# A change to a kernel

A Trainium2 kernel in raw Bass. Each change is traced through the code before it is run; then its result is given, and at the end why.

## The inputs

From the reference program:

~~~python
D_MODEL = 1024
BATCH = 1
SEQ = 512
DEPTH = 2
N_MIXERS = 2
RMS_EPS = 1e-6
L2_EPS = 1e-6
GDN_HEADS = 8
GDN_DK = 128
GDN_DV = 128
GDN_CONV = 4
GDN_CHUNK = 64
GDN_QK_WIDTH = GDN_HEADS * GDN_DK
GDN_V_WIDTH = GDN_HEADS * GDN_DV
GDN_IN_WIDTH = 2 * GDN_QK_WIDTH + 2 * GDN_V_WIDTH + 2 * GDN_HEADS
DIL_GROUPS = ((128, 1), (512, 4), (2048, 16))
N_DIL_GROUPS = 3
DIL_HEADS_PER_GROUP = 8
DIL_HEAD_DIM = 64
DIL_TOTAL_HEADS = N_DIL_GROUPS * DIL_HEADS_PER_GROUP
DIL_IN_WIDTH = 3 * DIL_TOTAL_HEADS * DIL_HEAD_DIM
DIL_OUT_WIDTH = DIL_HEADS_PER_GROUP * DIL_HEAD_DIM
ALIBI_MAX_BIAS = 8.0
FFN_HIDDEN = -(-8 * D_MODEL // (3 * 256)) * 256
GRID_W = 64
CTX_LEN = 256
HEAD_DIM = 64
NA_HEADS = 6
NA_WIN_R = 8
NA_WIN_C = 16
SG_GROUPS = 4
SG_CHUNK = 128
GQA_Q_HEADS = 6
GQA_KV_HEADS = 2
Q_BLOCK = 128
ROPE_THETA = 10000.0
D_A = NA_HEADS * HEAD_DIM
D_B = SG_GROUPS * HEAD_DIM
D_C = GQA_Q_HEADS * HEAD_DIM
D_MIX = D_A + D_B + D_C
D_KV_C = GQA_KV_HEADS * HEAD_DIM
N_MOD = 6
def setup_inputs(seed=0):
    out = dict(first_inputs(seed))
    for name, value in second_inputs(seed + 1).items():
        if name != "x":
            out[name + "_2"] = value
    return out
def setup_inputs(seed=0):
    import zlib
    import numpy as np
    out = dict(_drawn_inputs(seed))
    spreads = {}
    factors = {'norm_mix': 4.924,
     'norm_ffn': 4.906,
     'gdn_norm_w': 8.0,
     'dil_q_norm': 8.0,
     'dil_k_norm': 8.0,
     'b_mod_2': 3.411,
     'rpb_2': 40.598,
     'b_s_2': 31.312,
     'g_sgu_2': 31.084,
     'g_q_2': 8.0,
     'g_k_2': 8.0,
     'g_out_2': 8.0}
    for name, (base, spread) in spreads.items():
        noise = np.random.default_rng([zlib.crc32(name.encode()), seed]).standard_normal(out[name].shape)
        drawn = base * np.exp(spread * noise) if base else spread * noise
        out[name] = jnp.asarray(drawn.astype(out[name].dtype))
    for name, factor in factors.items():
        out[name] = (out[name] * factor).astype(out[name].dtype)
    return out
~~~

## The kernel

This version passes the check below. Parts that the changes do not touch are left out, as marked.

~~~python
from contextlib import ExitStack
import numpy as np
import concourse.bass as bass
from concourse import mybir
F32 = mybir.dt.float32
F32R = mybir.dt.float32r
ALU = mybir.AluOpType
ACT = mybir.ActivationFunctionType
AX = mybir.AxisListType.X
S, LC, D = 512, 256, 1024
FF = 2816
ALPHA = 4.0 ** 0.25
EPS = 1e-6
BIG = 1e30
NS = 3
UN = 33792
C_NMIX, C_NFFN, C_GNW, C_CONV, C_DQ, C_DK, C_ALOG, C_DT = 0, 16, 32, 33, 129, 130, 131, 132
C_C, C_BMOD, C_GQ, C_GK, C_GOUT, C_LN, C_BS = 133, 149, 245, 247, 249, 265, 329
NCOL = 337
K_ID, K_ONE, K_BONE, K_EPS, K_RES = 0, 128, 256, 384, 392
K_GDN = K_RES
N_GDN = 7 * 128 + 128 + 512
K_DIL = K_GDN + N_GDN
N_DIL = 1280
K_NA = K_DIL + N_DIL
N_NA = 64 + 1024 + 128 + 128
NK = K_NA + N_NA
# ... lines 28 to 68 left out
class Engine:
    def __init__(self, sem):
        self.sem, self.n, self.queue, self.seen = sem, 0, [], {}
    def wait(self, *after):
        for t in after:
            if t is None:
                continue
            if isinstance(t, list):
                self.wait(*t)
            elif self.seen.get(id(t[0]), 0) < t[1]:
                self.seen[id(t[0])] = t[1]
                self.queue.append((None, t[0], t[1]))
    def __call__(self, fn, *after):
        self.wait(*after)
        self.n += 1
        self.queue.append((fn, self.sem, 1))
        return (self.sem, self.n)
    def quiet(self, fn, *after):
        self.wait(*after)
        self.queue.append((fn, None, 0))
    def dma(self, fn, lane, *after):
        self.wait(*after)
        lane[1] += 16
        self.queue.append((fn, lane[0], 16))
        return (lane[0], lane[1])
    def emit(self, eng):
        for fn, sem, n in self.queue:
            if fn is None:
                eng.wait_ge(sem, n)
            elif sem is None:
                fn(eng)
            else:
                fn(eng).then_inc(sem, n)
class Pair:
    def __init__(self, x, y):
        self.x, self.y = x, y
    def __getitem__(self, i):
        return (self.x, self.y)[i[1] // 4][i[0], i[1] % 4, i[2]]
class Banks:
    def __init__(self, tiles):
        self.tiles, self.free, self.i = tiles, [None] * len(tiles), 0
    def take(self):
        b = self.i % len(self.tiles)
        self.i += 1
        return b, self.tiles[b], self.free[b]
    def done(self, b, token):
        self.free[b] = token
def build(nc, a, out, stop=None, dump=None):
    ctx = ExitStack()
    with ctx:
        def sb(name, shape):
            return ctx.enter_context(nc.sbuf_tensor(name, shape, F32))
        def sem(name):
            return ctx.enter_context(nc.semaphore(name))
        def view(v, shape):
            if len(shape) == 2:
                v = v.rearrange("p (a b) -> p a b", a=shape[0])
            elif len(shape) == 3:
                v = v.rearrange("p (a b c) -> p a b c", a=shape[0], b=shape[1])
            return v
        X = sb("X", [128, 8, S])
        KC = sb("KC", [128, K_RES])
        COL = sb("COL", [128, NCOL])
        MODS = [sb(f"MOD{l}", [128, 48, 2]) for l in range(2)]
        SCT = sb("SCT", [128, 8, 2])
        AC = sb("AC", [128, 32])
        SQ = [sb(f"SQ{i}", [128, 512]) for i in range(2)]
        RR = [sb(f"RR{i}", [128, 512]) for i in range(2)]
        at = -(-nc.sbuf_base // 64) * 64
        ring, ring_lo = ([view(nc.alloc_sbuf_tensor_at(f"ring{n}{i}", [128, 4096], ty, offset=at + 16384 * i)[:, :],
                               (8, 512)) for i in range(NS)] for n, ty in (("", F32), ("lo", F32R)))
        at += 16384 * NS
        U = nc.alloc_sbuf_tensor_at("U", [128, UN], F32, offset=at)
        H = U[:, 0:4096].rearrange("p (a b) -> p a b", a=8)
        psum = [ctx.enter_context(nc.psum_tensor(f"ps{i}", [128, 512], F32))[:, :] for i in range(8)]
        PE, DV, AC_, PO, SP = (Engine(sem(n)) for n in ("s_pe", "s_dve", "s_act", "s_pool", "s_sp"))
        AE = AC_
        wl = [[sem(f"w{i}"), 0] for i in range(NS)]
        misc = {}
        def lane(name):
            if name not in misc:
                misc[name] = [sem("d_" + name), 0]
            return misc[name]
        B = Banks(psum)
        ident = KC[:, K_ID:K_ID + 128]
# ... lines 154 to 156 left out
        def col(n):
            return COL[:, n:n + 1]
        def arena(off, *shape):
            off += 4096
            assert off + int(np.prod(shape)) <= UN
            return view(U[:, off:off + int(np.prod(shape))], shape)
        def last():
            return [(e.sem, e.n) for e in (PE, DV, AE, PO) if e.n]
        def fence():
            t = last()
            for e in (DV, AE, PO):
                e.wait(t)
            return t
        slot_free = [None] * NS
        slot_n = [0]
        def weights(*parts):
            i = slot_n[0] % NS
            slot_n[0] += 1
            SP.wait(slot_free[i])
            for view, src in parts:
                t = SP.dma(lambda e, v=view(ring[i]), s=src: e.dma_start(v, s), wl[i])
            return i, ring[i], t
        def wtile(src, k, n):
            return weights((lambda r: r[:, 0:k, 0:n], src.rearrange("(k p) n -> p k n", p=128)))
        def mm(bank, groups, *after):
            PE.wait(*after)
            n = len(groups)
            t = None
            for g, (o, prs) in enumerate(groups):
                for i, (l, r, *tok) in enumerate(prs):
                    PE.wait(*tok)
                    f = (lambda e, o=o, l=l, r=r, st=(i == 0), sp=(i == len(prs) - 1):
                         e.matmul(o, l, r, start=st, stop=sp))
                    if g == n - 1 and i == len(prs) - 1:
                        t = PE(f)
                    else:
                        PE.quiet(f)
            return t
        def tp(outs, *after):
            PE.wait(*after)
            t = None
            for o, i in outs:
                k = i.shape[0]
                f = lambda e, o=o, i=i, k=k: e.transpose(o, i, ident[0:k, 0:k])
                t = PE(f) if i is outs[-1][1] else PE.quiet(f)
            return t
        table = [None]
        def act(o, i, fn, *after, **kw):
            if fn in (ACT.Exp, ACT.Ln) and table[0] != "log":
                AE.quiet(lambda e: e.preload_act_table_set("natural_log_exp_and_others"))
                table[0] = "log"
            elif fn in (ACT.Silu, ACT.Gelu_apprx_tanh, ACT.Sigmoid):
                table[0] = "other"
            return AE(lambda e: e.activation(o, i, fn, **kw), *after)
        def tt(o, x, y, op, *after, e=None):
            return (e or DV)(lambda q: q.tensor_tensor(o, x, y, op), *after)
        def ts(o, x, s1, s2, o0, o1, *after, e=None):
            if s2 is None:
                return (e or DV)(lambda q: q.tensor_scalar(o, x, s1, None, o0), *after)
            return (e or DV)(lambda q: q.tensor_scalar(o, x, s1, s2, o0, o1), *after)
        def stt(o, x, s, y, o0, o1, *after):
            return DV(lambda q: q.scalar_tensor_tensor(o, x, s, y, o0, o1), *after)
        def cp(o, x, *after):
            return DV(lambda q: q.tensor_copy(o, x), *after)
        M, A_ = ALU.mult, ALU.add
        sqf, rrf = [None, None], [None, None]
        cnt = {"sq": 0, "rr": 0}
        def sq_of(src, n, *after):
            i = cnt["sq"] % 2
            cnt["sq"] += 1
            t = act(SQ[i][:, 0:n], src, ACT.Square, sqf[i], *after)
            return i, SQ[i][:, 0:n], t
        def rstd(ps, bank, n, scale, eps, t):
            i = cnt["rr"] % 2
            cnt["rr"] += 1
            r = RR[i][:, 0:n]
            t = act(r, ps, ACT.Ln, t, rrf[i], scale=scale, bias=eps)
            B.done(bank, t)
            t = act(r, r, ACT.Exp, t, scale=-0.5)
            return i, r, t
        def sumsq(srcs, n, mat, *after):
            b, ps, fr = B.take()
            PE.wait(fr)
            for k, s in enumerate(srcs):
                i, q, t = sq_of(s, n, *after)
                f = (lambda e, q=q, k=k: e.matmul(ps[:, 0:n], mat, q, start=(k == 0),
                                                  stop=(k == len(srcs) - 1)))
                t = PE(f, t)
                sqf[i] = t
            return b, ps[:, 0:n], t
        def rms(x, h, w, *after):
            b, ps, t = sumsq([x[:, k, :] for k in range(8)], S, ones, *after)
            i, r, t = rstd(ps, b, S, 1.0 / D, e1, t)
            hold = last()
            for k in range(8):
                t = stt(h[:, k, :], x[:, k, :], col(w + k), r, M, M, t, hold)
            rrf[i] = t
            return t
        def layernorm(streams, eps, mid=None, each=None):
            hold = last()
            bank, toks, read = [], [], []
            for x, h, n, g, b_, after in streams:
                bk, ps, fr = B.take()
                t = mm(bk, [(ps[:, 0:n], [(ones, x[:, k, :]) for k in range(8)])], fr, after)
                bank.append((bk, ps, t))
            for (x, h, n, g, b_, _), (bk, ps, t) in zip(streams, bank):
                toks.append([stt(h[:, k, :], ps[:, 0:n], -1.0 / D, x[:, k, :], M, A_, t, hold) for k in range(8)])
                B.done(bk, toks[-1][-1])
                read.append(toks[-1][-1])
            bank = []
            for s, (x, h, n, g, b_, _) in enumerate(streams):
                b, ps, fr = B.take()
                PE.wait(fr)
                for k in range(8):
                    i, q, tq = sq_of(h[:, k, :], n, toks[s][k])
                    t = PE(lambda e, q=q, k=k, o=ps[:, 0:n]: e.matmul(o, ones, q, start=(k == 0), stop=(k == 7)), tq)
                    sqf[i] = t
                bank.append((b, ps, t))
            if mid:
                mid()
            out_, late = [], []
            for s, ((x, h, n, g, b_, _), (b, ps, t)) in enumerate(zip(streams, bank)):
                i, r, t = rstd(ps[:, 0:n], b, n, 1.0 / D, eps, t)
                out_.append([])
                for k in range(8):
                    tk = tt(h[:, k, :], h[:, k, :], r, M, t)
                    rrf[i] = tk
                    to = act(h[:, k, :], h[:, k, :], ACT.Identity, tk, scale=g(k), bias=b_(k))
                    late.append((s, k, to))
                    if not each:
                        out_[-1].append(to)
                while each and late:
                    out_[s].append(each(*late.pop(0)))
            return out_, read
        def linear(w, kt, streams, evac, *after):
            n = w.shape[1]
            PE.wait(*after)
            late = []
            for c in range(0, n, 512):
                m = min(512, n - c)
                si, sl, tw = wtile(w[:, c:c + m], kt, m)
                for j in range(m // 128):
                    for s, (h, nt) in enumerate(streams):
                        if h is None:
                            continue
                        b, ps, fr = B.take()
                        t = mm(b, [(ps[:, 0:nt], [(sl[:, k, j * 128:(j + 1) * 128], h[:, k, :])
                                                  for k in range(kt)])], fr, tw)
                        if late:
                            late.pop()()
                        late.append(lambda b=b, j=c // 128 + j, s=s, o=ps[:, 0:nt], t=t: B.done(b, evac(j, s, o, t)))
                slot_free[si] = t
            late.pop()()
        def linear_tok(w, streams, evac, *after):
            n = w.shape[1]
            PE.wait(*after)
            si, sl, tw = wtile(w, 8, n)
            for s, (h, nt) in enumerate(streams):
                for q in range(nt // 128):
                    b, ps, fr = B.take()
                    t = mm(b, [(ps[:, 0:n], [(h[:, k, q * 128:(q + 1) * 128], sl[:, k, 0:n])
                                             for k in range(8)])], fr, tw)
                    B.done(b, evac(q, s, ps[:, 0:n], t))
            slot_free[si] = t
        named = {}
        def ru(off, n):
            if (off, n) not in named:
                named[off, n] = nc.alloc_sbuf_tensor_at(f"R{off}_{n}", [128, n], F32R, offset=at + 4 * off)[:, :]
            return named[off, n]
        def split(hi, lo, src, *after, e=None):
            t = (e or PO)(lambda q: q.tensor_copy(hi, src), *after)
            return tt(lo, src, hi, ALU.subtract, t)
        def split_act(hi, lo, src, *after):
            t = act(hi, src, ACT.Copy, *after)
            return tt(lo, src, hi, ALU.subtract, t)
        def three(ws, xs, ks, tk=None):
            out = []
            for k in ks:
                t = tk[k] if tk else None
                out += [(ws(0, k), xs(0, k), t), (ws(0, k), xs(1, k), t), (ws(1, k), xs(0, k), t)]
            return out
        def parts(off, hi_off, kt, n, tiles, *after):
            hi, lo = view(ru(hi_off, kt * n), (kt, n)), view(ru(off, kt * n), (kt, n))
            src = view(U[:, off:off + kt * n], (kt, n))
            tk = [(split_act if k % 2 else split)(hi[:, k, :], lo[:, k, :], src[:, k, :], tiles and tiles[k], *after)
                  for k in range(kt)]
            return hi, lo, n, tk
        WH, whf = [None] * 3, [None] * 3
        def wh_at(off, *after):
            for i in range(3):
                WH[i] = ru(off + 1024 * i, 1024)
                whf[i] = list(after)
            cnt["wh"] = 0
        def piece(si, tw, sel, shape):
            i = cnt["wh"] % 3
            cnt["wh"] += 1
            n = int(np.prod(shape))
            hi, lo = view(WH[i][:, 0:n], shape), sel(ring_lo[si])
            t = act(hi, sel(ring[si]), ACT.Copy, tw, whf[i])
            return i, (hi, lo), tt(lo, sel(ring[si]), hi, ALU.subtract, t)
        class Products:
            def __init__(self, plan, kt, evac):
                self.plan, self.kt, self.evac = plan, kt, evac
                self.todo = [(g, j) for g, (_, st) in enumerate(plan) for j in range(len(st))]
                self.slot, self.ready = {}, {}
            def prep(self, n):
                if n < len(self.todo) and n not in self.ready:
                    g, j = self.todo[n]
                    if j == 0:
                        self.slot[g] = self.plan[g][0]()
                    si, _, tw = self.slot[g]
                    self.ready[n] = piece(si, tw, lambda r: r[:, 0:self.kt, j * 128:(j + 1) * 128], (self.kt, 128))
            def run(self, after, then=None):
                PE.wait(*after)
                self.prep(0)
                self.prep(1)
# ... lines 373 to 391 left out
                late.pop()()
        def linear3(w, kt, streams, evac):
            return Products([(lambda c=c: wtile(w[:, c:min(c + 512, w.shape[1])], kt, min(512, w.shape[1] - c)),
                              [streams] * (min(512, w.shape[1] - c) // 128)) for c in range(0, w.shape[1], 512)],
                            kt, evac)
        class linear_tok3:
            def __init__(self, w, streams, evac):
                self.w, self.streams, self.evac, self.ready = w, streams, evac, {}
            def prep(self, c):
                if c < 4 and c not in self.ready:
                    n = self.w.shape[1]
                    if c == 0:
                        self.slot = wtile(self.w, 8, n)
                    self.ready[c] = piece(self.slot[0], self.slot[2], lambda r: r[:, 2 * c:2 * c + 2, 0:n], (2, n))
            def run(self, after, then=None):
                n = self.w.shape[1]
                PE.wait(*after)
                self.prep(0)
                self.prep(1)
                tiles = [(s, q, x) + B.take() for s, x in enumerate(self.streams) for q in range(x[2] // 128)]
                for c in range(4):
# ... lines 413 to 416 left out
                    for m, (s, q, x, b, ps, fr) in enumerate(tiles):
                        PE.wait(fr, tp_)
                        for k in range(2):
                            PE.wait(x[3][2 * c + k])
                            for u, (p, r) in enumerate(((0, 0), (1, 0), (0, 1))):
                                f = (lambda e, o=ps[:, 0:n], l=x[p][:, 2 * c + k, q * 128:(q + 1) * 128],
# ... lines 423 to 432 left out
        def chain(calls, *after):
            for n, c in enumerate(calls):
                c.run(after if n == 0 else (), calls[n + 1] if n + 1 < len(calls) else None)
        HR = [[view(ru(o, 4096), (8, S)) for o in (0, 4096)],
              [view(ru(o, 2048), (8, LC)) for o in (8192, 10240)]]
        WR = [[ru(12288 + 4096 * i + 2048 * p, 2048) for p in range(2)] for i in range(3)]
        GR_ = [[[view(ru(24576 + 2048 * b + 1024 * p, 1024), (2, S)) for p in range(2)] for b in range(2)],
               [[view(ru(28672 + 1024 * b + 512 * p, 512), (2, LC)) for p in range(2)] for b in range(2)]]
        HT = [view(U[:, 24576:28672], (8, S)), view(U[:, 28672:30720], (8, LC))]
        TG = [U[:, 30720 + 512 * i:31232 + 512 * i] for i in range(2)]
        def to_parts(s, k, t):
            return (split_act if k % 2 else split)(HR[s][0][:, k, :], HR[s][1][:, k, :], HT[s][:, k, :], t)
        def ffn(wi, wo, ns, evac, prelude):
            tw = [None] * 3
            wfree = [None] * 3
# ... lines 448 to 452 left out
            def w_in(c):
                si, sl, t = weights(
                    (lambda r: r[:, :, 0:256], wi[:, c * 256:(c + 1) * 256].rearrange("(k p) n -> p k n", p=128)),
                    (lambda r: r[:, :, 256:512],
                     wi[:, FF + c * 256:FF + (c + 1) * 256].rearrange("(k p) n -> p k n", p=128)))
                for p in range(2):
                    hi, lo = (view(z, (8, 256)) for z in WR[p])
                    tw[p] = split_act(hi, lo, sl[:, :, p * 256:(p + 1) * 256], t, wfree[p])
                slot_free[si] = [tw[0], tw[1]]
            def w_out(c):
                if c % 2 == 0:
                    k = min(4, 22 - 2 * c)
                    outs["w"] = weights((lambda r: r.rearrange("p a b -> p (a b)")[:, 0:1024 * k].rearrange(
                        "p (k n) -> p k n", k=k), wo[256 * c:256 * c + 128 * k, :].rearrange("(k p) n -> p k n", p=128)))
                si, sl, t = outs["w"]
                src = sl.rearrange("p a b -> p (a b)")[:, 2048 * (c % 2):2048 * (c % 2) + 2048]
                hi, lo = WR[2]
                tw[2] = split_act(hi, lo, src, t, wfree[2])
                slot_free[si] = tw[2]
# ... lines 472 to 531 left out
        def attention(jobs, Lb, Pb, ready, hooks={}):
            state, turned = [], []
            def scores(n):
                segs, _, _, note = jobs[n]
                tn = note() if note else None
                L = Lb[n % 2]
# ... lines 538 to 560 left out
            def turn(n):
                te, width = state[n]
                L, P = Lb[n % 2], Pb[n % 2]
# ... lines 564 to 579 left out
            def values(n):
                _, vals, o, _ = jobs[n]
                P = Pb[n % 2]
# ... lines 583 to 609 left out
            def half(g):
                si, sl, tw = w[0]
                b, ps, fr = B.take()
                t = mm(b, [(ps[0:2, :], [(SCT[:, k, :], sl[:, k, :]) for k in range(4 * g, 4 * g + 4)])], fr, tw, tsc)
                return si, b, ps[0:2, :], t
            def first():
                w.append(wtile(a["w_mod"][l][:, c * 512:(c + 1) * 512], 8, 512))
                si, b, ps, t = half(0)
                B.done(b, cp(MR[0], ps, t, mrf[0]))
# ... lines 619 to 631 left out
                    z = MODS[l][:, 4 * c:4 * c + 4, :]
                    t = ts(z, z, 1.0, None, A_, None, t)
            return first, second
        def finish(*after, src=None):
            AE.wait(*after)
            t = AE.dma(lambda e: e.dma_start(out, (src or X)[:, :, :]), lane("out"))
            AE.wait(t)
        tk0 = AE.dma(lambda e: e.dma_start(KC[:, :], a["kc"][:, 0:K_RES]), lane("kc"))
        tcol = AE.dma(lambda e: e.dma_start(COL[:, :], a["cols"]), lane("col"))
        tx = AE.dma(lambda e: e.dma_start(X[:, :, :], a["x"]), lane("x"))
        boot = [tk0, tcol, tx]
        for e in (PE, DV, AE, PO):
            e.wait(boot)
        tsc = act(SCT[:, :, :], COL[:, C_C:C_C + 16].rearrange("p (k s) -> p k s", s=2), ACT.Silu)
        GM = arena(0, 8, 128)
# ... lines 647 to 650 left out
        GC = arena(o_, 4, 8); o_ += 32
        BT = arena(o_, 4, 8); o_ += 32
        EG = arena(o_, 4, 8); o_ += 32
        KB = arena(o_, 4, 8); o_ += 32
        GL = arena(o_, 4, 8); o_ += 32
        TL = arena(o_, 4, 8); o_ += 32
        CD = arena(o_, 4, 8); o_ += 32
        NE = arena(o_, 8); o_ += 8
        bufs = [o_ + 2048 * n for n in range(10)]
        SO = o_ + 20480
# ... lines 661 to 666 left out
        si, sl, tw = weights((lambda r: r[:, :, 0:16],
                              wg[:, 4096:4112].rearrange("(k p) n -> p k n", p=128)))
        ba, pa, fa = B.take()
        bb, pb, fb = B.take()
        ta = mm(ba, [(pa[0:8, :], [(sl[:, k, 0:8], H[:, k, :]) for k in range(8)])], fa, tw, th)
        tb = mm(bb, [(pb[0:8, :], [(sl[:, k, 8:16], H[:, k, :]) for k in range(8)])], fb)
        slot_free[si] = tb
        hr = parts(0, 4096 + SO + 2048, 8, S, None, tb)
        hs = [hr]
        rg, rb = (r[0:8, :] for r in rows)
        dt = COL[0:8, C_DT:C_DT + 1]
        t1 = act(NE[0:8, 0:1], COL[0:8, C_ALOG:C_ALOG + 1], ACT.Exp)
# ... lines 679 to 689 left out
        b, ps, fr = B.take()
# ... lines 691 to 699 left out
        def conv(j, dst, ps, t):
            i = cnt.setdefault("cv", 0) % 2
            cnt["cv"] += 1
            c = cv[i]
            w = C_CONV + 4 * j
            fr = cvf[i]
            t0 = PO(lambda e, c=c: e.memset(c[:, 0:3], 0.0), fr, tgr, hold)
            tc = act(c[:, 3:515], ps, ACT.Copy, t, fr, tgr, hold)
            tv = ts(dst, c[:, 3:515], col(w + 3), None, M, None, tc, t0, hold)
            for n in (2, 1, 0):
                tv = stt(dst, c[:, n:n + 512], col(w + n), dst, M, A_, tv)
            cvf[i] = tv
            act(dst, dst, ACT.Silu, tv)
            return tc
        cvf = [None, None]
        for hg in range(2):
# ... lines 716 to 719 left out
            T, TT = v, k
            tp_ = None
            chain([linear3(wg[:, which * 1024 + hg * 512:which * 1024 + (hg + 1) * 512], 8, [hr],
                           lambda j, s, ps, t, which=which, dst=dst: conv(which * 8 + hg * 4 + j, dst[:, j, :], ps, t))
                   for which, dst in ((0, q), (1, k), (2, v))])
            tsil = (AE.sem, AE.n)
            gl_tok = []
            ends = []
            for h in range(4):
                hh = hg * 4 + h
                for x_, scale, eps in ((q, 128.0, None), (k, 1.0, e1)):
                    b, ps, t = sumsq([x_[:, h, :]], 512, ones, tsil)
# ... lines 732 to 775 left out
            for c in range(4):
# ... lines 777 to 790 left out
                kv.append(t)
            free3 = [(PE.sem, PE.n)]
            tT = [kv] * 4
            for n in range(7):
                for h in range(4):
                    c4 = lambda z: z[:, h, :].rearrange("p (a b) -> p a b", a=4)
                    idb = ident.unsqueeze(1).broadcast_to([128, 4, 128])
                    sl4 = lambda z, c: ident if z is None else z[:, h, c * 128:(c + 1) * 128]
                    Tn, TTn = (None, None) if n == 0 else (T, TT)
                    b, ps, fr = B.take()
                    t = mm(b, [(ps[:, c * 128:(c + 1) * 128], [(AT[:, h, c * 128:(c + 1) * 128], sl4(Tn, c))])
                               for c in range(4)], fr, tT[h], ends)
                    tx_ = tt(c4(Xb), ps[:, :].rearrange("p (a b) -> p a b", a=4),
                             GM[:, n:n + 1, :].broadcast_to([128, 4, 128]), M, t, tT[h])
                    B.done(b, tx_)
                    b2, ps2, fr2 = B.take()
                    t = mm(b2, [(ps2[:, c * 128:(c + 1) * 128], [(Xb[:, h, c * 128:(c + 1) * 128], sl4(TTn, c))])
                                for c in range(4)], fr2, tx_)
                    if n < 6:
                        b1, ps1, fr1 = B.take()
                        t_ = mm(b1, [(ps1[:, c * 128:(c + 1) * 128], [(sl4(TTn, c), Xb[:, h, c * 128:(c + 1) * 128])])
                                     for c in range(4)], fr1)
                        t1_ = tt(c4(T), idb if n == 0 else c4(T), ps1[:, :].rearrange("p (a b) -> p a b", a=4),
                                 ALU.subtract, t_, free3)
                        B.done(b1, t1_)
                    else:
                        t_ = t
                    t2_ = tt(c4(TT), idb if n == 0 else c4(TT), ps2[:, :].rearrange("p (a b) -> p a b", a=4),
                             ALU.subtract, t_, free3)
                    B.done(b2, t2_)
                    tT[h] = [t1_, t2_]
            W = DT
            tw_ = []
            for h in range(4):
# ... lines 825 to 831 left out
            SS = [Xb[:, 0, :], Xb[:, 1, :]]
            VN = [Xb[:, 2, :], Xb[:, 3, :]]
# ... lines 834 to 859 left out
            Z = AT
            def zev(j, s, ps, t):
                return act(Z[:, j, :], ps, ACT.Silu, t)
# ... lines 863 to 865 left out
            O = arena((SO, bufs[0])[hg], 4, 512)
            for h in range(4):
                b, ps, t = sumsq([oraw[:, h, :]], 512, ones, tz)
                i, r, t = rstd(ps, b, 512, 1.0 / 128, e1, t)
                t = tt(oraw[:, h, :], oraw[:, h, :], r, M, t)
                rrf[i] = t
                t = stt(O[:, h, :], oraw[:, h, :], col(C_GNW), Z[:, h, :], M, M, t)
            if hg == 0:
                O0 = O
        O1 = O
        def add_x(j, s, ps, t):
            return tt(X[:, j, :], X[:, j, :], ps, A_, t)
        after = last()
        p0, p1 = (parts(o, 4096 + bufs[5 + n], 4, S, None, after) for n, o in enumerate((4096 + SO, 4096 + bufs[0])))
        wh_at(4096 + bufs[7], *after)
        chain([linear3(a["gdn_w_out"], 8, [(Pair(p0[0], p1[0]), Pair(p0[1], p1[1]), S, p0[3] + p1[3])], add_x)])
        txx = (DV.sem, DV.n)
        if stop == "gdn":
            finish(txx)
            return emit(nc, ctx, PE, DV, AE, PO, SP)
        def ffn1(l):
            def prelude(mid):
                fence()
                b, ps, t = sumsq([X[:, k, :] for k in range(8)], S, ones, (DV.sem, DV.n))
                mid()
                i, r, t = rstd(ps, b, S, 1.0 / D, e1, t)
                tk = [stt(HT[0][:, k, :], X[:, k, :], col(C_NFFN + 8 * l + k), r, M, M, t) for k in range(8)]
                rrf[i] = tk[-1]
                return [[to_parts(0, k, t) for k, t in enumerate(tk)]]
            ffn(a["ffn_w_in"][l], a["ffn_w_out"][l], [S], add_x, prelude)
        ffn1(0)
        if stop == "ffn0":
            finish((DV.sem, DV.n))
            return emit(nc, ctx, PE, DV, AE, PO, SP)
        fence()
        tq = last()
        QD, KD, VD = arena(0, 12, 512), arena(6144, 12, 512), arena(12288, 4, 1536)
        DI = arena(18432, 1280)
        PB = [arena(19712, 1280), arena(20992, 1280)]
# ... lines 905 to 908 left out
        def headnorm(dst, ps, n, g, scale, eps, t):
            b, p2, t = sumsq([ps], n, bones, t)
            i, r, t = rstd(p2, b, n, scale, eps, t)
            t = stt(dst, ps, g, r, M, M, t)
            rrf[i] = t
            return t
        hr = parts(0, 4096 + 19712, 8, S, None, th)
        hs = [hr]
# ... lines 917 to 924 left out
        tv = [(AE.sem, AE.n), (DV.sem, DV.n), (PE.sem, PE.n)]
        HF = H[:, :, :].rearrange("p a b -> p (a b)")
        BI = [HF[:, 0:1280], BI2]
        LB = [HF[:, 1280:2560], HF[:, 2560:3840]]
        OTK = [arena(23552, 512), arena(24064, 512), SQ[0], SQ[1]]
        bt = {}
        def dil_bias(h, *after):
            t = None
            for g, (o0, o1) in enumerate(((0, 256), (256, 768), (768, 1280))):
                slope = float(2.0 ** (-8.0 * (g * 8 + h + 1) / 24))
                t = act(BI[h % 2][:, o0:o1], DI[:, o0:o1], ACT.Copy, tdi, tv, *after, scale=slope)
            bt[h] = t
# ... lines 937 to 955 left out
        def mod_hooks(l, step, hooks=hooks):
            n = 0.0
            for c in range(12):
                for f in mod_piece(l, c):
                    hooks.setdefault(int(n), []).append(f)
                    n += step
        mod_hooks(0, 1.3)
        to = attention(jobs, LB, PB, tv, hooks)
        OF = arena(0, 4, 512)
        tf = None
        fr_ = (PE.sem, PE.n)
        for j in range(4):
# ... lines 968 to 971 left out
            B.done(b, tf)
        tv = last()
        hr = parts(4096, 4096 + 2048, 4, S, None, tv)
        wh_at(4096 + 4096, *tv)
        chain([linear3(a["dil_w_out"], 4, [hr], add_x)])
        if stop == "dil":
            finish((DV.sem, DV.n))
            return emit(nc, ctx, PE, DV, AE, PO, SP)
        ffn1(1)
        if stop == "ffn1":
            finish((DV.sem, DV.n))
            return emit(nc, ctx, PE, DV, AE, PO, SP)
        fence()
        tq = last()
        XC = view(U[:, UN - 2048:UN], (8, LC))
        HC = view(U[:, UN - 4096:UN - 2048], (8, LC))
        AMAX = UN - 4096 - 4096
        txc = AE.dma(lambda e: e.dma_start(XC, a["ctx"]), lane("xc"), tq)
        tX, tXC = tq, txc
        def scaled(streams, read):
            for x, t in zip(streams, read):
                for k in range(8):
                    if k % 2:
                        ta = act(x[:, k, :], x[:, k, :], ACT.Copy, t, scale=ALPHA)
                    else:
                        tp_ = ts(x[:, k, :], x[:, k, :], ALPHA, 1.0, M, M, t, e=PO)
            return [ta, tp_]
        for l in range(2):
# ... lines 1000 to 1002 left out
            o = 0
            def take(*shape):
                nonlocal o
                v = arena(o, *shape)
                o += int(np.prod(shape))
                assert o <= AMAX, o
                return v
            QA, QAX, KA, KAX = take(3, S), take(3, LC), take(3, S), take(3, LC)
            VA, VAX = take(4, 384), take(2, 384)
            ZB, ZBX = take(4, 512), take(2, 512)
            QC, QCX, KCx, KCX = take(3, S), take(3, LC), take(1, S), take(1, LC)
            VC, VCX = take(4, 128), take(2, 128)
            NM = take(N_NA)
            WS = take(4, 128)
            GS = take(256)
            spare = 4096 + o
            EB = [take(14, 64), take(14, 64)]
            LB = [take(768), take(768)]
            PB = [take(768), take(768)]
            MR[0] = take(512)[0:2, :]
            STS, SG, SCR = take(6, 24), take(24), take(384)
            assert spare + 4096 + 2048 + 3072 <= 4096 + AMAX
            CO, SI, RM, FL = NM[:, 64:576], NM[:, 576:1088], NM[:, 1088:1216], NM[:, 1216:1344]
# ... lines 1026 to 1030 left out
            HP = [[view(ru(o, 8 * n), (8, n)) for o in (hi, lo)]
                  for hi, lo, n in ((spare, 0, S), (spare + 4096, UN - 4096, LC))]
            def halves(s, k, t):
                return (split_act if k % 2 else split)(HP[s][0][:, k, :], HP[s][1][:, k, :], (H, HC)[s][:, k, :], t)
            AE.wait(tmod)
            tk, read = layernorm([(X, H, S, mod(1, 0), mod(0, 0), tX), (XC, HC, LC, mod(1, 1), mod(0, 1), tXC)],
                                 e1, None, halves)
# ... lines 1038 to 1071 left out
                            lambda q, s, ps, t: act((ZB, ZBX)[s][:, q, :], ps, ACT.Gelu_apprx_tanh, t))]
            chain(calls)
            tv = last()
            if stop == "projH":
                finish(tv, src=H)
                return emit(nc, ctx, PE, DV, AE, PO, SP)
            if stop == "projW":
                finish(tv, src=ring[(slot_n[0] - 6) % 4])
                return emit(nc, ctx, PE, DV, AE, PO, SP)
            if stop == "proj":
                finish(tv, src=arena(0, 8, 512))
                return emit(nc, ctx, PE, DV, AE, PO, SP)
            if stop == "proj2":
                finish(tv, src=arena(4608, 8, 512))
                return emit(nc, ctx, PE, DV, AE, PO, SP)
            OT = H[:, :, :].rearrange("p a b -> p (a b)").rearrange("p (a b) -> p a b", a=4)
            OTX = HC.rearrange("p a b -> p (a b)").rearrange("p (a b) -> p a b", a=2)
            outs = [(0, OT, q) for q in range(4)] + ([(1, OTX, q) for q in range(2)] if l == 0 else [])
            def gating(n):
                s, ot, q = outs[n]
                zb = (ZB, ZBX)[s]
                ST, vv, st = STS[:, n, :], zb[:, q, 256:512], []
                def first():
                    t = DV(lambda e: e.bn_stats(ST[:, 0:6], vv), tv)
                    t = DV(lambda e: e.bn_aggr(ST[:, 16:18], ST[:, 0:6]), t)
                    t1 = act(ST[:, 18:19], ST[:, 17:18], ACT.Ln, t, tv, bias=e1)
                    t1 = act(ST[:, 18:19], ST[:, 18:19], ACT.Exp, t1, scale=-0.5)
                    st.append(t1)
                def second():
                    t = ts(vv, vv, ST[:, 16:17], ST[:, 18:19], ALU.subtract, M, st[0])
                    st.append(tt(vv, vv, GS, M, t, tgs))
                def third():
                    b, ps, fr = B.take()
                    t = mm(b, [(ps[:, g * 64:(g + 1) * 64], [(WS[:, g, :], vv[:, g * 64:(g + 1) * 64])])
                               for g in range(4)], fr, st[1], tws)
                    for g in range(4):
                        t2 = stt(ot[:, q, 384 + g * 64:384 + (g + 1) * 64], ps[:, g * 64:(g + 1) * 64],
                                 col(C_BS + 4 * l + g), zb[:, q, g * 64:(g + 1) * 64], A_, M, t, tv)
                    B.done(b, t2)
# ... lines 1111 to 1114 left out
                def first():
                    for n, (s, ot, q) in enumerate(outs):
                        t = act(SCR[:, 0:hi - lo], ot[:, q, lo:hi], ACT.Square, (DV.sem, DV.n), (AE.sem, AE.n), tv,
                                accum_out=cc[:, n:n + 1])
                    t = act(cc, cc, ACT.Ln, t, scale=1.0 / (hi - lo), bias=e1)
                    st.append(act(cc, cc, ACT.Exp, t, scale=-0.5))
                def second():
                    for n, (s, ot, q) in enumerate(outs):
                        t = ts(ot[:, q, lo:hi], ot[:, q, lo:hi], cc[:, n:n + 1], None, M, None, st[0])
                    st.append(t)
                return first, second, lambda: st[1]
            MG, MGX = arena(0, 8, S), arena(4096, 8, LC)
            tmg = [[None] * 8, [None] * 8]
            def back(k, tn, *after):
                for s, (ot, mg, nt) in enumerate(((OT, MG, 4), (OTX, MGX, 2))[:2 - l]):
                    b, ps, fr = B.take()
                    t = tp([(ps[:, q * 128:(q + 1) * 128], ot[:, q, k * 128:(k + 1) * 128]) for q in range(nt)],
                           fr, tn())
                    t = act(mg[:, k, :], ps[:, 0:nt * 128], ACT.Copy, t, *after, scale=col(C_GOUT + 8 * l + k))
                    B.done(b, t)
                    tmg[s][k] = t
            bl, bt = {}, {}
            def bias_load(h, fr):
                for r in range(2):
                    base = ((l * 6 + h) * 15 + (1 - r)) * 127
                    src = bass.AP(a["rpb"].tensor, base, [[1, 64], [127, 14], [1, 64]])
                    bl[h] = SP.dma(lambda e, src=src, r=r, h=h: e.dma_start(EB[h % 2][64 * r:64 * r + 64, :, :], src),
                                   lane(f"rpb{h % 2}"), fr)
            def bias_turn(h):
                pair = []
                for c in range(2):
                    b, ps, fr = B.take()
                    t = mm(b, [(ps[:, 0:448], [(FL, EB[h % 2][:, 7 * c:7 * c + 7, :])])], fr, bl[h], tnm)
                    pair.append((b, ps))
                for c, (b, ps) in enumerate(pair):
                    bt[h] = tt(EB[h % 2][:, 7 * c:7 * c + 7, :], ps[:, 0:448].rearrange("p (a b) -> p a b", a=7),
                               NM[:, 0:64].unsqueeze(1).broadcast_to([128, 7, 64]), A_, t)
                    B.done(b, bt[h])
# ... lines 1153 to 1156 left out
            for h in range(6):
                pb_, tile = 64 * (h % 2), h // 2
                E = EB[h % 2].rearrange("p a b -> p (a b)")
# ... lines 1160 to 1211 left out
            def gated(g):
                def evac(j, s, ps, t):
                    x = (X, XC)[s][:, j, :]
                    return stt(x, ps, MOD[:, 8 * g + j, s:s + 1], x, M, A_, t, held[-1])
                return evac
            m1 = parts(4096, 4096 + 6144, 8, S, tmg[0], tq_)
            m2 = parts(8192, 4096 + 10240, 8, LC, tmg[1], tq_) if l == 0 else None
            wh_at(4096 + 12288, *tq_)
            chain([linear3(a["w_o"][l], 8, [m1, m2], gated(2))])
            if stop == f"mix{l}":
                break
            def post(n_):
                c0 = C_LN + 32 * l + 16 * n_
                tq = (DV.sem, DV.n)
                gb = (lambda k: col(c0 + k)), (lambda k: col(c0 + 8 + k))
                r, _ = layernorm([(x, x, n) + gb + (tq,) for x, n in ((X, S), (XC, LC))[:2 - l]], e1)
                return [t[-1] for t in r]
            tt_ = post(0)
            if stop == f"post{l}":
                break
            def prelude(mid):
                fence()
                r, read = layernorm([(x, HT[s], (S, LC)[s], mod(4, s), mod(3, s), tt_[s])
                                     for s, x in enumerate((X, XC)[:2 - l])], e1, mid, to_parts)
                held.append(scaled((X, XC)[:2 - l], read))
                return r
            ffn(a["w_ffn_in"][l], a["w_ffn_out"][l], [S, LC][:2 - l], gated(5), prelude)
            tt_ = post(1)
            tX, tXC = tt_[0], tt_[-1]
            if stop == f"b2_{l}":
                break
        finish((AE.sem, AE.n), (PO.sem, PO.n), (DV.sem, DV.n))
        return emit(nc, ctx, PE, DV, AE, PO, SP)
def emit(nc, ctx, PE, DV, AE, PO, SP):
    block = ctx.enter_context(nc.Block())
    @block.sync
    def _(eng):
        SP.emit(eng)
    @block.tensor
    def _(eng):
        PE.emit(eng)
    @block.vector
    def _(eng):
        DV.emit(eng)
    @block.scalar
    def _(eng):
        AE.emit(eng)
    @block.gpsimd
    def _(eng):
        PO.emit(eng)
def layout(i):
    f = np.float32
    A = {k: np.ascontiguousarray(v) for k, v in i.items()}
    def feat(v, n=8):
        return v.reshape(n, 128).T
# ... lines 1267 to 1302 left out
def kernel(**inputs):
    import concourse.bacc as bacc
    from concourse.bass_utils import run_bass_kernel_spmd
    arrays = layout({k: np.asarray(v) for k, v in inputs.items()})
    nc = bacc.Bacc("TRN2", target_bir_lowering=False, num_devices=1)
    aps = {k: nc.dram_tensor("in_" + k, v.shape, F32, kind="ExternalInput").ap() for k, v in arrays.items()}
    out = nc.dram_tensor("out_0", (128, 8, S), F32, kind="ExternalOutput").ap()
    build(nc, aps, out)
    r = run_bass_kernel_spmd(nc, [{"in_" + k: v for k, v in arrays.items()}], core_ids=[0])
    y = np.asarray(r.results[0]["out_0"])
    return y.transpose(2, 1, 0).reshape(1, S, D)
~~~

## The check

Each version is built for the chip and then run in the instruction-level simulator with its race detector on. The run must end, and the outputs must be finite and agree with the reference within bounds. A version can fail by a data race, a semaphore race, a deadlock, NaN or inf, wrong values, a read of memory that it has not written, or a refusal by the build. The simulator fills memory that was never written with NaN and refuses most reads of bytes that still belong to an earlier tile. The race detector takes semaphore waits and drains, with what follows from them, as order. Queue order serves between TensorE's matmuls and transposes, except in the row-tile case below; on another engine it does not order a compute instruction's write after an earlier compute instruction's read, whatever the distance. It also counts as data races, when nothing orders them, two engines on one PSUM bank and 32-partition quadrant, reads included; two matmuls from different row tiles of one tiling mode into one bank and quadrant; and two Pool instructions in which different Q7 cores both read or both write the same 16 partitions, the cores being counted from each operand's start partition. A wait on an engine's compute instruction covers its earlier compute instructions. Most reads of SBUF or PSUM bytes last written under another tensor's name are refused, padding included.

## Change 1, to the kernel above

~~~diff
--- before.py
+++ after.py
@@ -113,7 +113,7 @@
         return b, self.tiles[b], self.free[b]
     def done(self, b, token):
         self.free[b] = token
-def build(nc, a, out, stop=None, dump=None):
+def build(nc, a, out):
     ctx = ExitStack()
     with ctx:
         def sb(name, shape):
@@ -288,36 +288,6 @@
                 while each and late:
                     out_[s].append(each(*late.pop(0)))
             return out_, read
-        def linear(w, kt, streams, evac, *after):
-            n = w.shape[1]
-            PE.wait(*after)
-            late = []
-            for c in range(0, n, 512):
-                m = min(512, n - c)
-                si, sl, tw = wtile(w[:, c:c + m], kt, m)
-                for j in range(m // 128):
-                    for s, (h, nt) in enumerate(streams):
-                        if h is None:
-                            continue
-                        b, ps, fr = B.take()
-                        t = mm(b, [(ps[:, 0:nt], [(sl[:, k, j * 128:(j + 1) * 128], h[:, k, :])
-                                                  for k in range(kt)])], fr, tw)
-                        if late:
-                            late.pop()()
-                        late.append(lambda b=b, j=c // 128 + j, s=s, o=ps[:, 0:nt], t=t: B.done(b, evac(j, s, o, t)))
-                slot_free[si] = t
-            late.pop()()
-        def linear_tok(w, streams, evac, *after):
-            n = w.shape[1]
-            PE.wait(*after)
-            si, sl, tw = wtile(w, 8, n)
-            for s, (h, nt) in enumerate(streams):
-                for q in range(nt // 128):
-                    b, ps, fr = B.take()
-                    t = mm(b, [(ps[:, 0:n], [(h[:, k, q * 128:(q + 1) * 128], sl[:, k, 0:n])
-                                             for k in range(8)])], fr, tw)
-                    B.done(b, evac(q, s, ps[:, 0:n], t))
-            slot_free[si] = t
         named = {}
         def ru(off, n):
             if (off, n) not in named:
@@ -632,9 +602,9 @@
                     z = MODS[l][:, 4 * c:4 * c + 4, :]
                     t = ts(z, z, 1.0, None, A_, None, t)
             return first, second
-        def finish(*after, src=None):
+        def finish(*after):
             AE.wait(*after)
-            t = AE.dma(lambda e: e.dma_start(out, (src or X)[:, :, :]), lane("out"))
+            t = AE.dma(lambda e: e.dma_start(out, X[:, :, :]), lane("out"))
             AE.wait(t)
         tk0 = AE.dma(lambda e: e.dma_start(KC[:, :], a["kc"][:, 0:K_RES]), lane("kc"))
         tcol = AE.dma(lambda e: e.dma_start(COL[:, :], a["cols"]), lane("col"))
@@ -672,7 +642,6 @@
         tb = mm(bb, [(pb[0:8, :], [(sl[:, k, 8:16], H[:, k, :]) for k in range(8)])], fb)
         slot_free[si] = tb
         hr = parts(0, 4096 + SO + 2048, 8, S, None, tb)
-        hs = [hr]
         rg, rb = (r[0:8, :] for r in rows)
         dt = COL[0:8, C_DT:C_DT + 1]
         t1 = act(NE[0:8, 0:1], COL[0:8, C_ALOG:C_ALOG + 1], ACT.Exp)
@@ -723,7 +692,6 @@
                            lambda j, s, ps, t, which=which, dst=dst: conv(which * 8 + hg * 4 + j, dst[:, j, :], ps, t))
                    for which, dst in ((0, q), (1, k), (2, v))])
             tsil = (AE.sem, AE.n)
-            gl_tok = []
             ends = []
             for h in range(4):
                 hh = hg * 4 + h
@@ -791,34 +759,38 @@
                 kv.append(t)
             free3 = [(PE.sem, PE.n)]
             tT = [kv] * 4
-            for n in range(7):
-                for h in range(4):
-                    c4 = lambda z: z[:, h, :].rearrange("p (a b) -> p a b", a=4)
-                    idb = ident.unsqueeze(1).broadcast_to([128, 4, 128])
-                    sl4 = lambda z, c: ident if z is None else z[:, h, c * 128:(c + 1) * 128]
-                    Tn, TTn = (None, None) if n == 0 else (T, TT)
-                    b, ps, fr = B.take()
-                    t = mm(b, [(ps[:, c * 128:(c + 1) * 128], [(AT[:, h, c * 128:(c + 1) * 128], sl4(Tn, c))])
-                               for c in range(4)], fr, tT[h], ends)
-                    tx_ = tt(c4(Xb), ps[:, :].rearrange("p (a b) -> p a b", a=4),
-                             GM[:, n:n + 1, :].broadcast_to([128, 4, 128]), M, t, tT[h])
-                    B.done(b, tx_)
-                    b2, ps2, fr2 = B.take()
-                    t = mm(b2, [(ps2[:, c * 128:(c + 1) * 128], [(Xb[:, h, c * 128:(c + 1) * 128], sl4(TTn, c))])
-                                for c in range(4)], fr2, tx_)
-                    if n < 6:
-                        b1, ps1, fr1 = B.take()
-                        t_ = mm(b1, [(ps1[:, c * 128:(c + 1) * 128], [(sl4(TTn, c), Xb[:, h, c * 128:(c + 1) * 128])])
-                                     for c in range(4)], fr1)
-                        t1_ = tt(c4(T), idb if n == 0 else c4(T), ps1[:, :].rearrange("p (a b) -> p a b", a=4),
-                                 ALU.subtract, t_, free3)
-                        B.done(b1, t1_)
-                    else:
-                        t_ = t
-                    t2_ = tt(c4(TT), idb if n == 0 else c4(TT), ps2[:, :].rearrange("p (a b) -> p a b", a=4),
-                             ALU.subtract, t_, free3)
-                    B.done(b2, t2_)
-                    tT[h] = [t1_, t2_]
+            c4 = lambda z, h: z[:, h, :].rearrange("p (a b) -> p a b", a=4)
+            p4 = lambda ps: ps[:, :].rearrange("p (a b) -> p a b", a=4)
+            at_ = lambda z, h, c: z[:, h, c * 128:(c + 1) * 128]
+            idb = ident.unsqueeze(1).broadcast_to([128, 4, 128])
+            def masked(n, h):
+                b, ps, fr = B.take()
+                t = mm(b, [(ps[:, c * 128:(c + 1) * 128], [(at_(AT, h, c), at_(T, h, c) if n else ident)])
+                           for c in range(4)], fr, tT[h], ends)
+                t = tt(c4(Xb, h), p4(ps), GM[:, n:n + 1, :].broadcast_to([128, 4, 128]), M, t, tT[h])
+                B.done(b, t)
+                return t
+            def level(n, h, tx_):
+                tt_ = lambda c: at_(TT, h, c) if n else ident
+                b2, ps2, fr2 = B.take()
+                t = mm(b2, [(ps2[:, c * 128:(c + 1) * 128], [(at_(Xb, h, c), tt_(c))]) for c in range(4)], fr2, tx_)
+                res_ = []
+                if n < 6:
+                    b1, ps1, fr1 = B.take()
+                    t = mm(b1, [(ps1[:, c * 128:(c + 1) * 128], [(tt_(c), at_(Xb, h, c))]) for c in range(4)], fr1)
+                    t1_ = tt(c4(T, h), c4(T, h) if n else idb, p4(ps1), ALU.subtract, t, free3)
+                    B.done(b1, t1_)
+                    res_.append(t1_)
+                t2_ = tt(c4(TT, h), c4(TT, h) if n else idb, p4(ps2), ALU.subtract, t, free3)
+                B.done(b2, t2_)
+                tT[h] = res_ + [t2_]
+            steps = [(n, h) for n in range(7) for h in range(4)]
+            nxt = masked(0, 0)
+            for i, (n, h) in enumerate(steps):
+                tm_ = nxt
+                if i + 1 < len(steps):
+                    nxt = masked(*steps[i + 1])
+                level(n, h, tm_)
             W = DT
             tw_ = []
             for h in range(4):
@@ -870,19 +842,12 @@
                 t = tt(oraw[:, h, :], oraw[:, h, :], r, M, t)
                 rrf[i] = t
                 t = stt(O[:, h, :], oraw[:, h, :], col(C_GNW), Z[:, h, :], M, M, t)
-            if hg == 0:
-                O0 = O
-        O1 = O
         def add_x(j, s, ps, t):
             return tt(X[:, j, :], X[:, j, :], ps, A_, t)
         after = last()
         p0, p1 = (parts(o, 4096 + bufs[5 + n], 4, S, None, after) for n, o in enumerate((4096 + SO, 4096 + bufs[0])))
         wh_at(4096 + bufs[7], *after)
         chain([linear3(a["gdn_w_out"], 8, [(Pair(p0[0], p1[0]), Pair(p0[1], p1[1]), S, p0[3] + p1[3])], add_x)])
-        txx = (DV.sem, DV.n)
-        if stop == "gdn":
-            finish(txx)
-            return emit(nc, ctx, PE, DV, AE, PO, SP)
         def ffn1(l):
             def prelude(mid):
                 fence()
@@ -894,9 +859,6 @@
                 return [[to_parts(0, k, t) for k, t in enumerate(tk)]]
             ffn(a["ffn_w_in"][l], a["ffn_w_out"][l], [S], add_x, prelude)
         ffn1(0)
-        if stop == "ffn0":
-            finish((DV.sem, DV.n))
-            return emit(nc, ctx, PE, DV, AE, PO, SP)
         fence()
         tq = last()
         QD, KD, VD = arena(0, 12, 512), arena(6144, 12, 512), arena(12288, 4, 1536)
@@ -974,13 +936,7 @@
         hr = parts(4096, 4096 + 2048, 4, S, None, tv)
         wh_at(4096 + 4096, *tv)
         chain([linear3(a["dil_w_out"], 4, [hr], add_x)])
-        if stop == "dil":
-            finish((DV.sem, DV.n))
-            return emit(nc, ctx, PE, DV, AE, PO, SP)
         ffn1(1)
-        if stop == "ffn1":
-            finish((DV.sem, DV.n))
-            return emit(nc, ctx, PE, DV, AE, PO, SP)
         fence()
         tq = last()
         XC = view(U[:, UN - 2048:UN], (8, LC))
@@ -1072,18 +1028,6 @@
                             lambda q, s, ps, t: act((ZB, ZBX)[s][:, q, :], ps, ACT.Gelu_apprx_tanh, t))]
             chain(calls)
             tv = last()
-            if stop == "projH":
-                finish(tv, src=H)
-                return emit(nc, ctx, PE, DV, AE, PO, SP)
-            if stop == "projW":
-                finish(tv, src=ring[(slot_n[0] - 6) % 4])
-                return emit(nc, ctx, PE, DV, AE, PO, SP)
-            if stop == "proj":
-                finish(tv, src=arena(0, 8, 512))
-                return emit(nc, ctx, PE, DV, AE, PO, SP)
-            if stop == "proj2":
-                finish(tv, src=arena(4608, 8, 512))
-                return emit(nc, ctx, PE, DV, AE, PO, SP)
             OT = H[:, :, :].rearrange("p a b -> p (a b)").rearrange("p (a b) -> p a b", a=4)
             OTX = HC.rearrange("p a b -> p (a b)").rearrange("p (a b) -> p a b", a=2)
             outs = [(0, OT, q) for q in range(4)] + ([(1, OTX, q) for q in range(2)] if l == 0 else [])
@@ -1218,8 +1162,6 @@
             m2 = parts(8192, 4096 + 10240, 8, LC, tmg[1], tq_) if l == 0 else None
             wh_at(4096 + 12288, *tq_)
             chain([linear3(a["w_o"][l], 8, [m1, m2], gated(2))])
-            if stop == f"mix{l}":
-                break
             def post(n_):
                 c0 = C_LN + 32 * l + 16 * n_
                 tq = (DV.sem, DV.n)
@@ -1227,8 +1169,6 @@
                 r, _ = layernorm([(x, x, n) + gb + (tq,) for x, n in ((X, S), (XC, LC))[:2 - l]], e1)
                 return [t[-1] for t in r]
             tt_ = post(0)
-            if stop == f"post{l}":
-                break
             def prelude(mid):
                 fence()
                 r, read = layernorm([(x, HT[s], (S, LC)[s], mod(4, s), mod(3, s), tt_[s])
@@ -1238,10 +1178,6 @@
             ffn(a["w_ffn_in"][l], a["w_ffn_out"][l], [S, LC][:2 - l], gated(5), prelude)
             tt_ = post(1)
             tX, tXC = tt_[0], tt_[-1]
-            if stop == f"b2_{l}":
-                break
-        finish((AE.sem, AE.n), (PO.sem, PO.n), (DV.sem, DV.n))
-        return emit(nc, ctx, PE, DV, AE, PO, SP)
 def emit(nc, ctx, PE, DV, AE, PO, SP):
     block = ctx.enter_context(nc.Block())
     @block.sync
~~~

### Trace

1. The hunks in order.
 - `def build(nc, a, out)`: drops the parameters `stop` and `dump`; no buffer.
 - `linear`, `linear_tok`: two helper definitions removed; they took banks and ring slots only when called.
 - `finish(*after)`: loses `src`; the DMA reads `X`, lane "out".
 - First `hs = [hr]` removed; `gl_tok = []` removed; names only.
 - Triangular inverse in `for hg`: `masked(n, h)` and `level(n, h, tx_)` replace the nested loop. Buffers `AT`, `T`, `TT`, `Xb`, `GM`, the rotation of 8 PSUM banks, PE and DVE semaphores.
 - `O0`, `O1` and `txx` removed; names only.
 - Early exits for "gdn", "ffn0", "dil", "ffn1", "projH", "projW", "proj", "proj2", "mix", "post" removed.
 - Last hunk: the "b2_" break goes, and with it `finish((AE.sem, AE.n), (PO.sem, PO.n), (DV.sem, DV.n))` and `return emit(nc, ctx, PE, DV, AE, PO, SP)`. Touches `out`, lane "out", and every queue.

2. Signature and helpers. `kernel` calls `build(nc, aps, out)`, three arguments, which matches. Printed projections such as those by `gdn_w_out`, `dil_w_out` and `w_o` go through `linear3` and `Products`; no printed line calls `linear` or `linear_tok`. Left-out lines could, and are not guessed at. The kept `hs = [hr]` after `headnorm` still serves the dilated section. `gl_tok`, `O0`, `O1` and `txx` have no printed use that remains, `finish(txx)` having gone too.

3. Inverse, first trips. `steps` has 28 entries, (0,0) to (6,3). `nxt = masked(0, 0)`: four matmuls of `AT` by `ident` into bank b, after `fr, tT[0], ends`, where `tT[0]` is `kv`; then DVE writes `Xb[:, 0, :]` from `ps` times `GM[:, 0:1, :]`, and `B.done` stores that token. At i=0, `masked(0, 1)` is issued to bank b+1, then `level(0, 0, tm_)` takes b+2 and b+3. Per step three banks pass, so a bank returns after 8 takes, between two and three steps later. Is any bank retaken before its `done`? Each `done` runs inside the same call as its `take`, so `free[b]` always holds the reader's token when retaken.

4. Middle trip, the wrap at (2,3) → (3,0). `masked(3, 0)` is issued before `level(2, 3)`. It reads `T[:, 0, :]`, written by `level(2, 0)` three steps earlier, and waits on `tT[0] = [t1_, t2_]` of that level. It overwrites `Xb[:, 0, :]`; the last readers were the two matmul groups of `level(2, 0)`. The DVE write waits on the new matmul `t`, and the PE had to wait for `t1_`, which waited for the PE token of group b1, and on TensorE a later matmul's completion covers earlier ones: the Trainium skill's TensorE page states that MATMULs start and complete in program order. The `Xb` overwrite is ordered.

5. In-place `T` and `TT`. `t1_` writes `T[:, h, :]` after `t` of group b1; the earlier reader, the matmuls of `masked(n, h)`, precede that in PE order. `t2_` writes `TT` after the same `t`, which covers both groups that read `tt_(c)`. When n is 0 the operand is `ident`, and the buffers `v`, `k` get their first write under `free3`, as the original had it. Could `level(n, 3)` disturb the `masked(n+1, 0)` already queued? It touches column block 3 only, while that one uses block 0.

6. Last trip. At n=6 the `b1` group is skipped, `t` is the b2 token, `res_` is empty, and `tT[h] = [t2_]`. The old list also held an old `t1_`; `t2_` is a later DVE instruction, and a wait on it covers the earlier ones. At i=27 no `masked` is issued, so `level(6, 3)` uses `nxt` from i=26. Operands keep their shapes: `c4(Xb, h)` is [128, 4, 128], `p4(ps)` the same, one PSUM input per DVE instruction. Matmul outputs are 128 columns in one bank. Names: `tt_` inside `level` is local, and calls are made at once, so rebinding of `T`, `i`, `h` does no harm. Left-out lines 825 to 831 might use `c4` or `sl4`; unseen. The rewrite holds on the printed lines.

7. `finish`. Its body now is `AE.dma(lambda e: e.dma_start(out, X[:, :, :]), lane("out"))`. Who calls it? The old callers were the `stop` branches, all removed, and the line after the layer loop. The last hunk's counts settle that the removal is real: 10 old lines, 6 new, namely three context lines, four removed, three context lines, with no plus line. After `tX, tXC = tt_[0], tt_[-1]` the next line is `def emit(...)`. So no call of `finish` is left in the printed code, and nothing stores to `out`.

8. What reaches the engines? `Engine.__call__`, `quiet`, `dma` and `wait` only append to `self.queue`. Real instructions come into being in `Engine.emit`, through `fn(eng).then_inc(sem, n)` and `eng.wait_ge(sem, n)`, and those run only inside module function `emit`, under `nc.Block()`. Every call `return emit(nc, ctx, PE, DV, AE, PO, SP)` has been deleted: the eight early ones and the final one. Is there another route? `kernel` runs `build(nc, aps, out)` and then `run_bass_kernel_spmd` directly, without a call of `emit`. So `build` fills Python lists, leaves `with ctx`, and returns None.

9. Consequence. The program holds none of the loads, matmuls or stores: no semaphore is waited on, so no deadlock or race can arise, and no SBUF or PSUM read happens. The DRAM tensor "out_0", of shape (128, 8, 512), is an ExternalOutput that no instruction writes. The check fills memory that was never written with NaN, so `r.results[0]["out_0"]` carries NaN into the transpose and the comparison. Could it be something else? A zero-filled output buffer would give finite wrong values, and a builder may reject an empty program or an unwritten output; the Trainium skill does not say how an empty kernel is treated.

10. Weighing. The inverse reordering, the deliberate part of the change, closes on every printed dependency. The lost tail is certain on every schedule: no instruction is emitted and `out` is never written. The change therefore should fail, and with the NaN fill the first symptom expected is NaN in the output; finite wrong values and a refusal are the weaker alternatives.

Verdict before the run: it produces NaN or inf (chance of passing: 3 in 100).

### Result

The version produced NaN or inf.

~~~text
output 0 (1, 512, 1024): relative error nan (under 2e-2 is asked for); farthest at (0, 0, 0): nan for -0.47424501180648804; 524288 of 524288 elements are not finite
~~~

## Trying a fix

Steps 7 to 9 found it: all 524288 elements of output 0 are nan, exactly the 1 × 512 × 1024 of `out`, which nothing stores. The repair must supply both lost tail calls, `finish` before `emit`, after the layer loop; the early exits stay removed.

~~~diff
--- before.py
+++ after.py
@@ -1179,4 +1179,6 @@
             tt_ = post(1)
             tX, tXC = tt_[0], tt_[-1]
+        finish((AE.sem, AE.n), (PO.sem, PO.n), (DV.sem, DV.n))
+        return emit(nc, ctx, PE, DV, AE, PO, SP)
 def emit(nc, ctx, PE, DV, AE, PO, SP):
     block = ctx.enter_context(nc.Block())
~~~

The two lines queue the store of `X` after the last Scalar, Pool and Vector work, then replay all queues while the context is open. The risk is that the rewritten inverse now runs for the first time: a left-out line may use a stale `t`, `b` or `ps` from the old loop. The printed order of `masked` and `level` closes for `Xb`, `T`, `TT` and the banks, and `build` already ran without a missing name, so a pass is likely. Chance of passing: 93 in 100.

The patched version passed the check.

The pass confirms that the two lines cure the fault and let the rewritten inverse run to correct values in the simulator; the patched version was not run on a chip. Nothing of the change is given up except the removal of that tail, and no order is added. The cause's "the 1 × 512 × 1024 of `out`" is the shape after the transpose and the reshape; `out` is (128, 8, 512). The forecast's stale names in left-out lines were a guess.

## Why change 1 failed

The code decides the case: a call on an `Engine` only records work, and the module function `emit` alone turns the queues into instructions, while `finish` alone stores to `out`. Before the change the unconditional pair at the end of `build` guaranteed both on the path without a `stop`. A chip would be harmed too, by the code: no computation and no store would be issued, so the kernel would write nothing to `out` (not run).

The trace in hindsight. Steps 7 and 8 decided it, and both hold: no remaining call of `finish`, then no remaining call of `emit`.

Step 9 left open a zero-filled output or a refusal of an empty program; the message settles both for the simulator, since the build went through and the values were not finite. Step 6 left open whether left-out lines use `c4` or `sl4`, and step 2 whether they call `linear` or `linear_tok`. The patched version passed with the rewritten inverse and those removals unchanged, which settles both doubts for the simulator.

To carry over. When a clean-up removes code from the build function of a kernel that queues its instructions in Python lists, check that the last unconditional store of the output and the last call that emits the queues are still there.
